# A change to a kernel

A Trainium2 kernel in raw Bass. Each change is traced through the code before it is run; then its result is given, and at the end why.

## The inputs

From the reference program:

~~~python
D_MODEL = 2048
BATCH = 1
SEQ = 256
DEPTH = 2
GRID_W = 64
CTX_LEN = 256
D_MIX = D_MODEL
D_CONV = D_MIX // 4
D_ATTN = D_MIX // 2
D_POOL = D_MIX // 4
N_HEADS = 8
V_DIM = D_ATTN // N_HEADS
QK_DIM = V_DIM // 2
ATTN_SCALE = QK_DIM ** -0.5
Q_BLOCK = 128
CONV_W = 3
POOL_WINDOWS = (2, 4, 8, 16)
N_POOL_GROUPS = 4
POOL_GROUP = D_POOL // N_POOL_GROUPS
ROPE_THETA = 10000.0
LN_EPS = 1e-5
RMS_EPS = 1e-5
DEEPNORM_ALPHA = (2 * DEPTH) ** 0.25
DEEPNORM_BETA = (8 * DEPTH) ** -0.25
SPLIT_SIZES = (D_CONV, D_CONV, D_CONV, D_CONV, D_ATTN, D_ATTN, D_ATTN, D_ATTN, D_POOL, D_POOL)
SPLIT_POINTS = tuple(int(s) for s in np.cumsum(SPLIT_SIZES)[:-1])
D_IN = sum(SPLIT_SIZES)
ATT_K_OFF = 4 * D_CONV + D_ATTN
ATT_V_END = 4 * D_CONV + 3 * D_ATTN
DEPTH_2 = 1
HEAD_DIM = 128
N_HEADS_MOBA = D_MODEL // (2 * HEAD_DIM)
N_HEADS_FOX = D_MODEL // (2 * HEAD_DIM)
MOBA_WIDTH = N_HEADS_MOBA * HEAD_DIM
FOX_WIDTH = N_HEADS_FOX * HEAD_DIM
MOBA_BLOCK = 256
MOBA_TOPK = 3
def setup_inputs(seed=0):
    out = dict(first_inputs(seed))
    for name, value in second_inputs(seed + 1).items():
        if name != "x":
            out[name + "_2"] = value
    return out
def setup_inputs(seed=0):
    import zlib
    import numpy as np
    out = dict(_drawn_inputs(seed))
    spreads = {}
    factors = {'ctx': 2.933,
     'b_mod': 5.718,
     'lam_q1': 8.0,
     'lam_k1': 8.0,
     'lam_q2': 8.0,
     'lam_k2': 8.0,
     'subln_g': 8.0,
     'pool_scale': 8.0,
     'norm_mix_g_2': 5.645,
     'norm_mlp_g_2': 3.241,
     'norm_final_g_2': 2.764}
    for name, (base, spread) in spreads.items():
        noise = np.random.default_rng([zlib.crc32(name.encode()), seed]).standard_normal(out[name].shape)
        drawn = base * np.exp(spread * noise) if base else spread * noise
        out[name] = __import__('jax').numpy.asarray(drawn.astype(out[name].dtype))
    for name, factor in factors.items():
        out[name] = (out[name] * factor).astype(out[name].dtype)
    return out
~~~

## The kernel

This version passes the check below. Parts that the changes do not touch are left out, as marked.

~~~python
import math
from contextlib import ExitStack
import numpy as np
import concourse.bass as bass
from concourse import mybir
F32 = mybir.dt.float32
F32R = mybir.dt.float32r
ALU = mybir.AluOpType
ACT = mybir.ActivationFunctionType
AX = mybir.AxisListType.X
P = 128
D = 2048
TOK = 256
WIDE = 2 * TOK
KT = D // P
LAYERS = 2
HEADS = 8
QK = 64
ALPHA = (2 * LAYERS) ** 0.25
# ... lines 20 to 30 left out
RAW_SLOTS = 4
SPLIT_SLOTS = 4
NMOD = 3 * D // P
# ... lines 34 to 41 left out
W_OUT0 = W_IN0 + 60
W_IN1 = W_OUT0 + 16
W_OUT1 = W_IN1 + 56
# ... lines 45 to 73 left out
    first, last = mods_before(turn), mods_before(turn + 1) - 1
# ... lines 75 to 81 left out
VEC_COLS = {}
# ... lines 83 to 91 left out
        self.engine, self.own, self.base, self.count, self.last = engine, own, 0, 0, None
    def inc_own(self, instruction):
        instruction.then_inc(self.own, 1)
        self.count += 1
        self.last = (self.own, self.base + self.count)
    def inc(self, instruction, semaphore, value):
        instruction.then_inc(semaphore, 1)
        self.last = (semaphore, value)
# ... lines 100 to 104 left out
        self.last = (self.own, self.base)
# ... lines 106 to 109 left out
        self.last = (self.own, self.base + self.count)
class Unit:
    def __init__(self, first, i=0, per=0, j=0):
        self.exact = (first, i, per, j)
        start = first + j
        assert per % RAW_SLOTS == 0 and (per == 0 or start >= AHEAD)
        self.fixed = start if per == 0 else None
        self.number = start + per * i
        place = weight_place(start)
        self.slot = place % RAW_SLOTS
        self.wave = place // RAW_SLOTS + per // RAW_SLOTS * i
        self.parity = start % 2
        self.bank = 0 if start < PAIRS else start % 2
        self.back = 1 if start <= PAIRS else 2
        self.taken = taken_before(start) + per * i
    def ahead(self, n):
        first, i, per, j = self.exact
        return Unit(first, i, per, j + n)
    def taken_as(self, number):
        self.taken = number
        return self
    def early(self, n):
        return self.fixed is not None and self.fixed < n
def two_blocks(nc, stream, tokens, cond, vectors, lam_in, pool_w, w_forget, rope, squares, tables, final_gain, out):
    ctx = ExitStack()
    with ctx:
# ... lines 136 to 154 left out
        res = place("res", [KT, WIDE])
# ... lines 156 to 181 left out
        mod = place("mod", [LAYERS * NMOD, 2])
# ... lines 183 to 187 left out
        tiny = place("tiny", [64])
# ... lines 189 to 199 left out
        eps_ln, eps_rms, one = (tiny[:, 8 + n:9 + n] for n in range(3))
# ... lines 201 to 221 left out
        x_res = [work[:, 2, :], work[:, 3, :]]
# ... lines 223 to 265 left out
        banks = [ctx.enter_context(nc.psum_tensor(f"bank{n}", [P, WIDE], F32)) for n in range(8)]
        gemm_bank, att = banks[0:2], banks[2:8]
# ... lines 268 to 287 left out
        half_used = sem("half_used")
        z_full = sem("z_full")
        z_used = sem("z_used")
# ... lines 291 to 315 left out
        xres_in = [sem(f"xres_in{n}") for n in range(2)]
# ... lines 317 to 365 left out
        act_own, dve_own, pool_own = sem("act_own"), sem("dve_own"), sem("pool_own")
# ... lines 367 to 376 left out
        SLOTS = len(IN_SLOTS)
# ... lines 378 to 386 left out
        def _(sp):
            def load(place, slot):
                sp.dma_start(raw[:, slot, :], stream[place]).then_inc(raw_full[slot], 16)
# ... lines 390 to 394 left out
            for place in range(PLACES + RAW_SLOTS):
                before = place - RAW_SLOTS
                if before in mod_at and mod_at[before] >= GATED:
                    sp.wait_ge(gate_used, mod_at[before] - GATED + 1)
# ... lines 399 to 406 left out
                elif before in mod_at:
                    sp.wait_ge(mod_mm, mod_at[before] + 1)
                elif before in weight_at:
                    sp.wait_ge(lo_done, 2 * weight_at[before] + 2)
# ... lines 411 to 436 left out
        def _(pool):
            own = InOrder(pool, pool_own)
            own.inc_own(pool.memset(pad_a[:], 0.0))
            def windows(l, g):
# ... lines 441 to 445 left out
                pool.wait_ge(z_used, Unit(W_IN[l] + V_UNITS[l] + SLOTS * g + 3).taken + 1)
# ... lines 447 to 502 left out
            for b in range(2):
                if b == 0:
                    pool.wait_ge(z_used, taken_before(W_OUT0))
                    pool.wait_ge(o_full, HEADS)
                pool.dma_start(x_res[b], tokens[:, b, :]).then_inc(xres_in[b], 16)
            with pool.Fori(0, KT // 2 - 1) as i:
                for b in range(2):
                    pool.wait_ge(z_used, taken_before(W_OUT0) + 2 * i + b + 1)
                    pool.dma_start(x_res[b], tokens[:, 2 * i + b + 2, :]).then_inc(xres_in[b], 16)
# ... lines 512 to 519 left out
        def _(act):
# ... lines 521 to 524 left out
            def round_half(unit, g):
                if g == 0:
                    act.wait_ge(raw_full[unit.slot], 16 * (unit.wave + 1))
                if not unit.early(2):
                    act.wait_ge(half_used, 2 * unit.number + g + 1 - SPLIT_SLOTS)
# ... lines 530 to 532 left out
            def take(unit, gain=None):
                act.wait_ge(half_used, 2 * unit.number + 2)
                if unit.fixed == PAIRS + 1:
                    act.wait_ge(mod_done, TURNS)
                elif not unit.early(V_UNITS[0] + 1):
                    act.wait_ge(z_used, unit.taken + 1 - unit.back)
# ... lines 539 to 541 left out
                else:
                    for s in range(2):
                        cols = slice(TOK * s, TOK * (s + 1))
# ... lines 545 to 547 left out
            def split(unit):
                round_half(unit, 0)
                round_half(unit, 1)
            def take_v(l, group, rows, used):
                act.wait_ge(half_used, used)
                for t in rows:
# ... lines 554 to 556 left out
                    else:
                        for n in range(2):
                            last = act.activation(v_heads(l, 4 + 2 * n, 2, t),
                                                  bank[:, TOK * n:TOK * (n + 1)].rearrange("p (h d) -> p h d", h=2), ACT.Copy)
                    own.inc(last, v_out, 8 * l + 4 * group + t + 1)
            def values(l):
                first = W_IN[l]
                if l == 0:
                    split(Unit(8))
                    take_v(0, 0, range(4), 16)
                    split(Unit(9))
                    take_v(0, 1, range(3), 16)
                    for n in range(10, 14):
                        split(Unit(n))
                    take_v(0, 1, range(3, 4), 24)
                    return
                split(Unit(first + 4))
                take_v(1, 0, range(4), 2 * first + 8)
                for n in range(5, 9):
                    split(Unit(first + n))
                split(Unit(first + 9))
                take_v(1, 1, range(4), 2 * first + 16)
            def slot(unit, gate=None, wide=True, after=None, last=False, gain=None, between=None, late=False, chain=None,
                     target=None):
                if not (last or between and late):
                    round_half(unit.ahead(2), 0)
                take(unit, gain)
                if chain:
                    chain()
                if between:
                    between()
                if gate is not None:
                    if wide:
                        own.wait_own()
                    else:
                        act.wait_ge(z_sum, gate - 16 + 1)
                    t = WIDE if wide else TOK
                    own.inc(act.activation(se[:, 0:t] if target is None else target, z[:, unit.bank, 0:t], ACT.Tanh, scale=0.5),
                               se_full, gate + 1)
                if not (last or between):
                    round_half(unit.ahead(2), 1)
                if after:
                    after()
            def take_mod(turn, b, row):
                act.wait_ge(mod_mm, mods_before(turn + 1))
                t = 2 * P if turn < KT else WIDE
                own.inc(act.activation(z[:, row, 0:t], gemm_bank[b][:, 0:t], ACT.Copy), modz_full, turn + 1)
            def round_even(k):
# ... lines 605 to 607 left out
                for s in range(2):
                    cols = slice(TOK * s, TOK * (s + 1))
                    last = act.activation(h_tmp[0][:, cols], res[:, k, cols], ACT.Identity,
                                          scale=mod[:, KT + k, s:s + 1], bias=mod[:, k, s:s + 1])
                own.inc_own(last)
                own.wait_own()
                act.activation(x[:, k, 0, :], h_tmp[0], ACT.Copy).then_inc(xhi_done, 1)
            act.wait_ge(cond_in, 16)
            act.activation(cond_e[:], cond_sb[:], ACT.Exp, scale=-1.0).then_inc(cond_exp, 1)
            for k in range(KT):
                take_mod(k, 0, 0)
                if k % 2 == 0:
                    if k:
                        split(Unit(k // 2))
                    act.wait_ge(mod_done, k + 1)
                    round_even(k)
                    if k == 0:
                        split(Unit(0))
                else:
                    act.wait_ge(h_odd, k // 2 + 1)
                    act.activation(x[:, k, 0, :], h_tmp[1], ACT.Copy).then_inc(xhi_done, 1)
            values(0)
            act.wait_ge(lam_sum, 1)
            for l in range(LAYERS):
                last = act.activation(tiny[:, 4 * l:4 * l + 2], tiny[:, 4 * l:4 * l + 2], ACT.Exp)
# ... lines 633 to 642 left out
            def late_tile(k):
                act.activation(x_late[:, k, 0, :], res[:, LATE[k], TOK:WIDE], ACT.Copy).then_inc(xhi_done, 1)
            def last_tiles(unit):
                act.wait_ge(ot_used, 8 + 7)
                late_tile(12)
                act.wait_ge(z_used, unit.taken)
                late_tile(13)
                act.wait_ge(z_used, unit.taken + 1)
                late_tile(14)
                round_half(unit.ahead(2), 1)
                act.wait_ge(ot_used, 8 + 8)
                late_tile(15)
            def layer_in(l):
                n_tiles = 4 if l == 0 else 2
                for unit, s, kind, p, half, wide in in_slots(l):
# ... lines 658 to 662 left out
                    def chain():
                        if kind in ("cu", "cg"):
                            n = 3 if l == 0 else 2
                            head = 2 * p + int(kind == "cg")
                            for c in range(n):
                                act.wait_ge(t_done, t_banks(l, head) + c + 1)
                                own.inc(act.activation(a_t[:, c, :], att[c][:, :], ACT.Copy),
# ... lines 670 to 681 left out
                    def after():
                        if kind in ("q", "k"):
# ... lines 684 to 686 left out
                            if l == 0:
                                act.activation((context_q if kind == "q" else context_k)[:], z[:, unit.bank, TOK:WIDE], ACT.Copy)
                            own.inc(act.activation(rounded, z[:, unit.bank, 0:TOK if kind == "q" else WIDE], ACT.Copy),
# ... lines 690 to 694 left out
                        if l == 0 and p == 3 and s in (8, 10):
                            y_tile(wide_tile(int(s == 10)), int(s == 10), slice(0, WIDE))
                        if l == 1 and p == 3 and 7 <= s <= 10:
                            if s == 7:
                                act.wait_ge(ot_used, 8 + 6)
                                act.wait_ge(z_used, unit.taken - 7)
# ... lines 701 to 705 left out
                    def rest_of_operand():
                        if l == 1:
                            round_half(unit.ahead(2), 0)
                            last_tiles(unit)
                            return
                        act.wait_ge(lo_done, 2 * W_OUT0 + 1)
                        for k in range(WIDE_FIRST, KT):
                            if k == 13:
                                act.wait_ge(y_all, 1)
                            y_tile(wide_tile(k), k, slice(0, WIDE))
                        round_half(unit.ahead(2), 1)
                    slot(unit, gate=gate, wide=wide, after=after, chain=chain if early else None,
                         between=rest_of_operand if p == 3 and s == SLOTS - 1 else None, late=l == 1)
            def rough_rsqrt(t, eps, n, variance, ready, value):
                act.activation(tiny[:, 61:62], one, ACT.Ln)
# ... lines 721 to 724 left out
            def square(l, k, b, unit=None):
# ... lines 726 to 728 left out
                else:
                    act.wait_ge(z_used, unit.taken + 1)
                if not isinstance(k, int):
                    act.wait_ge(csq_used, 16 * l + k - (1 if l else 0))
                elif l or k >= 2:
                    act.wait_ge(csq_used, 16 * l + k - 1)
                act.activation(squared[b][:, 0:t], res[:, k, 0:t], ACT.Square).then_inc(csq_full, 1)
            def plain_out(begin, turns):
                with act.Fori(0, turns) as i:
                    own.enter_loop(i, 0)
                    for j in range(4):
                        slot(Unit(begin, i, 4, j))
                    own.leave_loop(turns)
            def layer_out(l):
                for k in range(KT):
                    if k == KT - 1:
                        square(l, k - 1, 0)
                    slot(Unit([W_OUT0, W_OUT1][l] + k), gain=k if l == 0 else None)
                    if 0 < k < KT - 1:
                        square(l, k - 1, (k + 1) % 2)
            def norm(l, t):
                square(l, KT - 1, 1)
                if l == 0:
                    act.wait_ge(gate_sum, 1)
                    act.wait_ge(z_used, taken_before(W_IN1))
                    own.inc(act.activation(z[:, 1, :], gemm_bank[0][:, :], ACT.Copy), modz_full, TURNS + 1)
                for k in range(KT):
                    act.wait_ge(scaled, 16 * l + k + 1)
                    if l == 0:
                        h = work[:, k % 4, :]
                        if k >= 4:
                            act.wait_ge(x_full, 32 + k - 3)
                        for s in range(2):
                            cols = slice(TOK * s, TOK * (s + 1))
                            last = act.activation(h[:, cols], res[:, k, cols], ACT.Identity,
                                                  scale=mod[:, NMOD + KT + k, s:s + 1], bias=mod[:, NMOD + k, s:s + 1])
                        own.inc_own(last)
                        own.wait_own()
                        act.activation(x[:, k, 0, :], h, ACT.Copy).then_inc(xhi_done, 1)
                        if k == 7:
                            split(Unit(W_IN1 + 2))
                        if k == 12:
                            split(Unit(W_IN1 + 3))
                    else:
# ... lines 773 to 775 left out
                        act.activation(xs[:, k, 0, :], r, ACT.Copy, scale=vcol("norm_mix_g", k)).then_inc(xhi_done, 1)
# ... lines 777 to 779 left out
                        if k % 2 and k >= 7:
                            split(Unit(W_IN2 + 2 + (k - 7) // 2))
                if l == 1:
                    split(Unit(W_IN2 + 7))
            def y_tile(target, k, cols):
                act.activation(target[:, 0, 0:cols.stop - cols.start], res[:, k, cols], ACT.Copy).then_inc(xhi_done, 1)
# ... lines 786 to 794 left out
            act.activation(wf_hi[:], wf_raw[:], ACT.Copy).then_inc(f_hi, 1)
            norm(1, TOK)
            rough_rsqrt(TOK, eps_rms, 2, att[1], sq_used, KT + 1)
            split(Unit(W_IN2 + 8))
# ... lines 799 to 801 left out
            own.inc(act.activation(gate_rows, gate_rows, ACT.Ln, bias=one[0:HEADS, :]), f_exp, 1)
            def take_v2(group):
                act.wait_ge(half_used, 2 * (W_IN2 + (7 if group < 2 else 4 * group + 3)) + 2)
                for t in range(2):
                    own.inc(act.activation(res[:, 4 * group:4 * group + 4, TOK + P * t:TOK + P * (t + 1)],
                                              v2_banks[group][t][:, :].rearrange("p (h d) -> p h d", h=4), ACT.Copy,
                                              scale=mix_rms[:, t:t + 1]), v_out, 16 + 2 * group + t + 1)
            split(Unit(W_IN2 + 9))
# ... lines 810 to 812 left out
            for n in range(10, 14):
                split(Unit(W_IN2 + n))
            take_v2(2)
            for n in range(14, 18):
                split(Unit(W_IN2 + n))
# ... lines 818 to 827 left out
            for p in range(HEADS):
                for s, kind in enumerate(IN2_SLOTS):
                    unit = Unit(W_IN2 + V_UNITS2 + SLOTS2 * p + s)
                    def after():
                        if kind in ("ga0", "gb0"):
                            c = int(kind == "gb0")
                            act.wait_ge(t_done, TBANKS1 + 2 * p + c + 1)
                            own.inc(act.activation(a_t[:, c, 0:3 * P], att[2][:, 0:3 * P], ACT.Copy),
# ... lines 836 to 839 left out
                        if p == HEADS - 1 and k is not None:
                            y_tile(proj_tile(k), k, slice(TOK, WIDE))
                    def rest_of_operand():
                        act.wait_ge(lo_done, 2 * W_PROJ)
                        for k in range(PROJ_FIRST, KT):
                            if k == KT - 1:
                                act.wait_ge(y_all, 2)
                            y_tile(proj_tile(k), k, slice(TOK, WIDE))
                        round_half(unit.ahead(2), 1)
                    gate = 32 + 4 * p + s - 4 if s >= 4 else None
                    target = gates[:, KT * int(kind[1] == "b") + 2 * p + s % 2, :] if s >= 4 else None
                    slot(unit, gate=gate, wide=False, after=after, target=target,
                         between=rest_of_operand if p == HEADS - 1 and kind == "gb1" else None)
            with act.Fori(0, 4) as i:
                own.enter_loop(i, 0)
                for j in range(4):
                    unit = Unit(W_PROJ, i, 4, j)
                    round_half(unit.ahead(2), 0)
                    act.wait_ge(half_used, 2 * unit.number + 2)
                    act.wait_ge(z_used, unit.taken - 1)
                    act.activation(z_b[:, j % 2, :], att[j % 2][:, :], ACT.Copy, scale=0.5)
                    own.inc(act.activation(z[:, j % 2, :], gemm_bank[j % 2][:, :], ACT.Copy, scale=0.5),
                               z_full, unit.taken + 1)
                    round_half(unit.ahead(2), 1)
                    act.wait_ge(z_used, unit.taken + 1)
                    act.activation(out2_x[:, 0, 4 * i + j, :], res[:, 4 * i + j, TOK:WIDE], ACT.Copy).then_inc(xhi_done, 1)
                own.leave_loop(4)
            with act.Fori(0, 4) as i:
                own.enter_loop(i, 0)
                for j in range(4):
                    unit = Unit(W_OUT2, i, 4, j)
                    k = 4 * i + j
                    def after():
                        act.wait_ge(h_full, k + 1)
                        act.activation(mlp_x[:, k, 0, :], h_tmp[j % 2][:, 0:TOK], ACT.Copy).then_inc(xhi_done, 1)
                        square(2, k, j % 2, unit)
                    slot(unit, after=after)
                own.leave_loop(4)
            rough_rsqrt(TOK, eps_rms, 3, att[1], ms_done, 1)
            def up(first, c):
                with act.Fori(0, 4) as i:
                    own.enter_loop(i, 0)
                    for j in range(4):
                        unit = Unit(first, i, 4, j).taken_as(taken_before(W_MLP) + 16 * c + 4 * i + j)
                        k = 4 * i + j
                        def after():
                            act.wait_ge(h_full, 16 + 16 * c + k + 1)
                            act.activation(hidden[:, k, 0, :], h_tmp[0][:, 0:TOK], ACT.Copy).then_inc(xhi_done, 1)
                            if c == 0 and j % 2:
                                m = 2 * i + j // 2
                                act.wait_ge(turned, m + 1)
                                act.activation(res[:, bass.ds(m, 2, step=8), TOK:WIDE], halves(att[4 + j // 2][:, :]), ACT.Copy)\
                                   .then_inc(turned_in, 1)
                        slot(unit, after=after)
                    own.leave_loop(4)
            def split_ahead(unit):
                round_half(unit.ahead(2), 0)
                round_half(unit.ahead(2), 1)
# ... lines 898 to 904 left out
            def scale_out(t, pieces, full):
                act.wait_ge(token_done, t + 1)
                for n in pieces:
                    act.activation(by_token(t, n), by_token(t, n), ACT.Copy, scale=token_rstd[:, t:t + 1])\
# ... lines 909 to 933 left out
        def _(dve):
# ... lines 935 to 937 left out
            def ts(o, a, s1, op0, s2=None, op1=None):
                if op1 is None:
                    own.inc_own(dve.tensor_scalar(o, a, s1, None, op0))
                else:
                    own.inc_own(dve.tensor_scalar(o, a, s1, s2, op0, op1))
            def stt(o, a, s, b, op0, op1):
                own.inc_own(dve.scalar_tensor_tensor(out=o, in0=a, scalar=s, in1=b, op0=op0, op1=op1))
            def fence():
                own.inc_own(dve.memset(tiny[:, 60:61], 0.0))
                own.wait_own()
            def announce(semaphore, value):
                fence()
                own.inc(dve.memset(tiny[:, 62:63], 0.0), semaphore, value)
                own.wait_own()
            def rest_half(unit, g):
                dve.wait_ge(hi_done, 2 * unit.number + g + 1)
                n = 2 * unit.parity + g
# ... lines 955 to 968 stand in the diff
                    after()
                if not (last or between or apart):
                    rest_half(unit.ahead(2), 1)
                if tail:
                    tail()
            def stt_i(o, a, s, b, op0, op1):
                return dve.scalar_tensor_tensor(out=o, in0=a, scalar=s, in1=b, op0=op0, op1=op1)
            dve.memset(conv_in[:], 0.0)
            dve.memset(eps_ln, LN_EPS)
            dve.memset(eps_rms, RMS_EPS)
            dve.memset(cond_x[:], 0.0)
            own.inc_own(dve.memset(gate_ones[:], 0.0))
            own.wait_own()
            own.inc_own(dve.memset(gate_ones[:, 2 * (SHARE - 1):2 * SHARE - 1], 1.0))
            own.inc_own(dve.memset(one, 1.0))
            dve.wait_ge(cond_exp, 1)
            ts(cond_e[:], cond_e[:], 1.0, ALU.add)
# ... lines 986 to 993 left out
            for l in range(LAYERS):
                scales = VEC_COLS["b_mod"] + NMOD * l + KT
                ts(vec[:, scales:scales + KT], vec[:, scales:scales + KT], 1.0, ALU.add)
            halved = vec[:, VEC_COLS["pool_scale"]:VEC_COLS["pool_scale"] + 4 * LAYERS]
            ts(halved, halved, 0.5, ALU.mult)
            own.wait_own()
            def gate_products(k):
                place, group, q = mod_place(GATED + k), k // 4, k % 4
                dve.wait_ge(raw_full[place % RAW_SLOTS], 16 * (place // RAW_SLOTS + 1))
                for j in range(4):
# ... lines 1004 to 1007 left out
                    else:
                        own.wait_own()
                        last = stt_i(gate_acc[group], w, c, gate_acc[group], ALU.mult, ALU.add)
# ... lines 1011 to 1015 left out
            def share_products(d):
# ... lines 1017 to 1021 left out
                for s in range(2):
                    for j in range(4):
                        if s or j:
                            own.wait_own()
                        last = dve.scalar_tensor_tensor(out=z[:, 1, :], in0=raw[:, place % RAW_SLOTS, WIDE * j:WIDE * (j + 1)],
# ... lines 1027 to 1034 left out
                for s in range(2):
                    target = mod[:, m:m + 4, s]
                    start = vec[:, VEC_COLS["b_mod"] + m:VEC_COLS["b_mod"] + m + 4] if q == 0 else target
                    tt(target, part[:, :, s], start, ALU.add)
            def modulation(turn, b, places):
                dve.wait_ge(mod_sum, turn + 1)
                sums_at = gemm_bank[b][:, 0:8 * SHARE].rearrange("p (c g s) -> p g c s", c=4, s=2)
                for m, first, n, c, width in places:
                    for s in range(2):
                        target = mod[:, m:m + width * n, s].rearrange("p (g c) -> p g c", g=n)
                        bias = vec[:, VEC_COLS["b_mod"] + m:VEC_COLS["b_mod"] + m + width * n]
                        last = dve.tensor_tensor(target, sums_at[:, first:first + n, c:c + width, s],
# ... lines 1047 to 1058 left out
            def split(unit):
                rest_half(unit, 0)
                rest_half(unit, 1)
            def values(l):
                for n in range(W_IN[l] + 4 if l else 8, W_IN[l] + V_UNITS[l] + 2):
                    split(Unit(n))
            for k in range(KT):
                if k and k % 2 == 0:
                    split(Unit(k // 2))
                modulation(k, 0, [(k, 0, 1, 0, 1), (KT + k, 0, 1, 1, 1)])
                if k % 2:
# ... lines 1070 to 1073 left out
                    for s in range(2):
                        cols = slice(TOK * s, TOK * (s + 1))
                        last = dve.tensor_scalar(h_tmp[1][:, cols], res[:, k, cols], mod[:, KT + k, s:s + 1],
                                                 mod[:, k, s:s + 1], ALU.mult, ALU.add)
                    own.inc(last, h_odd, k // 2 + 1)
                rest_x(0, k, h_tmp[k % 2], x, WIDE)
                if k == 0:
                    split(Unit(0))
# ... lines 1082 to 1089 left out
            for l in range(LAYERS):
                last = dve.reduce_sum(tiny[:, 4 * l:4 * l + 2],
# ... lines 1092 to 1094 left out
            for l in range(LAYERS):
                tt(tiny[:, 4 * l + 2:4 * l + 3], tiny[:, 4 * l + 1:4 * l + 2], tiny[:, 4 * l:4 * l + 1], ALU.subtract)
                own.wait_own()
                ts(tiny[:, 4 * l + 3:4 * l + 4], tiny[:, 4 * l + 2:4 * l + 3], -LAM_INIT[l], ALU.add)
                ts(vcol("subln_g", l), vcol("subln_g", l), 0.5 * (1.0 - LAM_INIT[l]), ALU.mult)
# ... lines 1100 to 1103 left out
            def layer_in(l):
                n_tiles = 4 if l == 0 else 2
                ycols = slice(0, WIDE) if l == 0 else slice(TOK, WIDE)
# ... lines 1107 to 1110 left out
                for unit, s, kind, p, half, wide in in_slots(l):
# ... lines 1112 to 1125 left out
                    def epilogue(zz):
# ... lines 1127 to 1134 left out
                        if kind in ("q", "k"):
                            count = qk_count(l, h, kind)
                            target, cols = (q_x, slice(0, TOK)) if kind == "q" else (k_x, slice(0, WIDE))
# ... lines 1138 to 1146 left out
                            return dve.tensor_tensor(target[:, 1, :], zz[:, cols], target[:, 0, :].bitcast(F32), ALU.subtract)
                        if kind == "ag":
                            dve.wait_ge(se_full, gate + 1)
                            return stt_i(res[:, 4 * p + half, ycols], se[:, 0:t_y], 1.0, zt, ALU.add, ALU.mult)
# ... lines 1151 to 1153 left out
                        if kind == "cc":
# ... lines 1155 to 1157 left out
                            ts(seq(y), conv_in[:, 0:nseq, 0:TOK], w[0], ALU.mult)
# ... lines 1159 to 1161 left out
                            return stt_i(seq(y), conv_in[:, 0:nseq, 2:TOK + 2], w[2], seq(y), ALU.mult, ALU.add)
                        if kind == "cb":
                            return dve.tensor_tensor(y, y, zt, ALU.mult)
                        if kind == "cg":
                            twice_silu(zt)
                            own.wait_own()
                            return stt_i(y, se[:, 0:t_y], 0.5, y, ALU.mult, ALU.mult)
# ... lines 1169 to 1176 left out
                        return stt_i(y, att[5][:, 0:t_y], vcol("pool_scale", 4 * l + p), se[:, 0:t_y],
                                     ALU.mult, ALU.mult)
                    def before():
                        if s in (3, 8):
                            h = 2 * p + int(s == 8)
                            for t in range(n_tiles):
# ... lines 1183 to 1186 left out
                                ts(probs(t, 0), probs(t, 0), inv[:, 2 * t:2 * t + 1], ALU.mult)
                                own.wait_own()
                                own.inc(stt_i(probs(t, 0), probs(t, 1), inv[:, 2 * t + 1:2 * t + 2], probs(t, 0),
                                                 ALU.mult, ALU.add), a_full, tiles(l, h) + t + 1)
                    def after():
# ... lines 1192 to 1204 left out
                        elif s in (6, 11):
# ... lines 1206 to 1209 left out
                            own.inc(stt_i(y, att[4][:, 0:t_y], vcol("subln_g", l), y, ALU.mult, ALU.mult), ot_used, hh + 1)
# ... lines 1211 to 1215 left out
                    def tail():
# ... lines 1217 to 1219 left out
                    if l == 0 and unit.fixed in TURN_ENDS:
                        inner = before
                        def before():
                            later_modulation(KT + TURN_ENDS.index(unit.fixed))
                            inner()
                    first_tiles = None
                    if l == 0 and p == 3 and s == SLOTS - 1:
                        def first_tiles():
                            for k in range(WIDE_FIRST, 8):
                                wide_rest(k)
                    elif l == 1 and p == 3 and s == SLOTS - 1:
                        def first_tiles():
                            pass
                    slot(unit, epilogue, before, after, between=first_tiles, late=l == 1, tail=tail)
                    if l == 0 and unit.fixed + 2 in BESIDE_DVE:
                        share_products(BESIDE_DVE.index(unit.fixed + 2))
                if l == 0:
# ... lines 1237 to 1242 stand in the diff
                    tt(zz[:, 0:TOK], zz[:, 0:TOK], zz[:, TOK:WIDE], ALU.add)
                    own.wait_own()
                    r = res[:, k, 0:TOK]
                    return stt_i(r, zz[:, 0:TOK], mod[:, NMOD + 2 * KT + k, 0:1], r, ALU.mult, ALU.add)
                return epilogue
            def centre(l, k):
                t = WIDE if l == 0 else TOK
                own.wait_own()
                own.inc(stt_i(res[:, k, 0:t], att[0][:, 0:t], -float(KT), res[:, k, 0:t], ALU.mult, ALU.add),
                        cen_done, 16 * l + k + 1)
                if k == KT - 1:
                    return
# ... lines 1255 to 1263 left out
                for a in (total, total_sq):
                    own.inc_own(dve.memset(a, 0.0))
            def layer_out(l):
                own.wait_own()
                clear_sums()
                for k in range(KT):
                    def before():
                        if l == 1:
                            r = res[:, k, 0:TOK]
                            ts(r, r, vcol("ln_g", k), ALU.mult, vcol("ln_b", k), ALU.add)
                        if k >= 2:
                            add_square(l, k - 2, k % 2)
# ... lines 1276 to 1281 stand in the diff
                            centre(l, 0)
                        if k:
                            centre(l, k)
                        if l == 0 and k == 7:
                            fold_affine()
# ... lines 1287 to 1293 stand in the diff
                    own.wait_own()
                    r = res[:, k, 0:TOK]
                    return dve.tensor_tensor(r, r, zz[:, 0:TOK], ALU.add)
                return epilogue
            def finish_rsqrt(t, eps, n, variance=att[1], target=rstd):
                dve.wait_ge(lnx_done, n - 1)
                tt(newton[:, 0:t], rstd[:, 0:t], rstd[:, 0:t], ALU.mult)
                own.wait_own()
                stt(newton[:, 0:t], variance[:, 0:t], eps, newton[:, 0:t], ALU.add, ALU.mult)
                own.wait_own()
                ts(newton[:, 0:t], newton[:, 0:t], -0.5, ALU.mult, 1.5, ALU.add)
                own.wait_own()
                tt(target[:, 0:t], rstd[:, 0:t], newton[:, 0:t], ALU.mult)
                own.wait_own()
            def norm(l, t):
# ... lines 1309 to 1319 left out
                own.inc(stt_i(norm_var[:, 0:n], square_cols, LN_EPS, norm_var[:, 0:n], ALU.add, ALU.subtract), var_full, l + 1)
                own.inc(dve.memset(tiny[:, 62:63], 0.0), csq_used, 16 * l + KT)
                def minus(k):
                    tt(res[:, k, 0:t], res[:, k, 0:t], mean, ALU.subtract)
                def rest(k):
# ... lines 1325 to 1328 left out
                    own.inc(stt_i(xs[:, k, 1, :], res[:, k, 0:TOK], vcol("norm_mix_g", k),
# ... lines 1330 to 1338 left out
                for k in range(KT):
# ... lines 1340 to 1349 left out
                    if l == 0 and k == 7:
                        split(Unit(W_IN1 + 2))
                    if l == 0 and k == 12:
                        split(Unit(W_IN1 + 3))
# ... lines 1354 to 1356 left out
                    if l == 1 and k % 2 and k >= 7:
                        split(Unit(W_IN2 + 2 + (k - 7) // 2))
                for k in range(KT - 2, KT):
                    rest(k)
                if l == 1:
                    split(Unit(W_IN2 + 7))
            def fold_affine():
                gain, bias = (vec[:, VEC_COLS[v]:VEC_COLS[v] + KT] for v in ("ln_g", "ln_b"))
                own.wait_own()
                for s in range(2):
                    shift, scale = (mod[:, NMOD + c * KT:NMOD + (c + 1) * KT, s] for c in range(2))
# ... lines 1368 to 1370 left out
                    tt(scale, scale, gain, ALU.mult)
                own.wait_own()
                ts(gain, gain, ALPHA, ALU.mult)
                ts(bias, bias, ALPHA, ALU.mult)
# ... lines 1375 to 1377 left out
            rest_half(Unit(W_OUT0 + 1), 1)
# ... lines 1379 to 1384 left out
            for g in range(2):
                rest_half(Unit(W_OUT1 + 1), g)
# ... lines 1387 to 1391 left out
            own.inc(dve.memset(tiny[:, 62:63], 0.0), mix_ready, 1)
            split(Unit(W_IN2 + 8))
# ... lines 1394 to 1400 left out
            ts(log_rows, log_rows, vcol("b_forget", 0)[0:HEADS, :], ALU.add)
            own.wait_own()
            ts(gate_rows, log_rows, -1.0, ALU.mult)
# ... lines 1404 to 1406 left out
            ts(log_rows, log_rows, 0.0, ALU.min)
# ... lines 1408 to 1410 left out
            split(Unit(W_IN2 + 9))
            dve.wait_ge(mix_mm, 1)
            own.inc(dve.tensor_copy(mix_rms, att[1][:, TOK:TOK + 2]), mix_in, 1)
            ts(vec[:, VEC_COLS["slope"]:VEC_COLS["slope"] + HEADS], vec[:, VEC_COLS["slope"]:VEC_COLS["slope"] + HEADS],
               1.0 / HEAD_SCALE, ALU.mult)
            for n in range(10, 18):
                split(Unit(W_IN2 + n))
# ... lines 1418 to 1420 left out
            for p in range(HEADS):
                for s, kind in enumerate(IN2_SLOTS):
# ... lines 1423 to 1425 left out
                    def epilogue(zz):
                        zt = zz[:, 0:TOK]
                        cols = slice(TOK * c, TOK * (c + 1))
                        tt(zt, zt, zz[:, TOK:WIDE], ALU.add)
                        own.wait_own()
                        if kind[0] in "qk":
                            target = q_t if kind[0] == "q" else k_t
                            return dve.tensor_tensor(target[:, cols], zt, rms_mix, ALU.mult)
                        own.inc(dve.tensor_tensor(zt, zt, rms_mix, ALU.mult), z_sum, gate - 16 + 1)
                        dve.wait_ge(se_full, gate + 1)
                        return dve.memset(tiny[:, 61:62], 0.0)
                    def before():
# ... lines 1438 to 1454 left out
                        elif kind == "ga0":
                            dve.wait_ge(f_cum, p + 1)
                            ts(cum_f[:], att[4][:, TOK + 2:TOK + 4], 1.0 / HEAD_SCALE, ALU.mult)
                        elif kind == "gb0":
                            take_output(p, 0)
                    def after():
# ... lines 1461 to 1493 left out
                    slot(unit, epilogue, before, after,
                         between=rest_of_operand if p == HEADS - 1 and kind == "gb1" else None)
            with dve.Fori(0, 4) as i:
                own.enter_loop(i, STEPS["proj"])
                for j in range(4):
                    unit = Unit(W_PROJ, i, 4, j)
                    k = 4 * i + j
                    def epilogue(zz):
# ... lines 1502 to 1513 left out
            with dve.Fori(0, 4) as i:
                own.enter_loop(i, STEPS["out2"])
                for j in range(4):
                    k = 4 * i + j
                    def after():
# ... lines 1519 to 1529 left out
            def take_last(t, unit):
                dve.wait_ge(half_used, 2 * unit.number + 2)
# ... lines 1532 to 1538 left out
            def take_down(c, n, b, unit):
                dve.wait_ge(half_used, 2 * unit.number + 2)
# ... lines 1541 to 1549 left out
            for c in range(4):
                def up(unit, k):
                    def epilogue(zz):
# ... lines 1553 to 1558 left out
                    def after():
# ... lines 1560 to 1627 left out
        def _(pe):
            def product(unit, mode, phase, operand, halfway=None):
                bank = gemm_bank[unit.bank]
                tile = operand if callable(operand) else lambda k: operand[:, k]
                for g in range(2):
                    pe.wait_ge(lo_done, 2 * unit.number + g + 1)
                    if g == 0:
                        if unit.fixed == PAIRS + 1:
                            pe.wait_ge(mod_done, TURNS)
                        elif not unit.early(V_UNITS[0] + 1):
                            pe.wait_ge(z_full, unit.taken + 1 - unit.back)
# ... lines 1639 to 1657 left out
                    else:
                        apart = mode == "pair"
# ... lines 1660 to 1669 left out
                    ins.then_inc(half_used, 1)
            def value_half(unit, g, begin, to, phase, operand, ready=None, also=None, rows_of=None):
                pe.wait_ge(lo_done, 2 * unit.number + g + 1)
# ... lines 1673 to 1701 left out
                ins.then_inc(half_used, 1)
# ... lines 1703 to 1744 left out
            def value_tile(k, group, rows_of):
                unit, g = Unit(k // 2), k % 2
                pe.wait_ge(lo_done, 2 * unit.number + g + 1)
# ... lines 1748 to 1755 left out
                if group == 1:
                    ins.then_inc(half_used, 1)
# ... lines 1758 to 1801 left out
            def layer_in(l):
# ... lines 1803 to 1805 left out
                for unit, s, kind, p, half, wide in in_slots(l):
                    halfway = mod_beside(unit.fixed) if l == 0 else None
                    product(unit, "wide" if wide else "narrow", 2 * l, x, halfway)
                    if kind == "ag":
                        h = 2 * p + half
                        pe.wait_ge(z_used, unit.taken)
# ... lines 1812 to 1869 left out
            def pivot(l, t):
                pe.wait_ge(z_used, taken_before([W_OUT0, W_OUT1][l]) + 1)
                pe.matmul(att[0][:, 0:t], mean_w[:], res[:, 0, 0:t], start=True, stop=True).then_inc(pivot_done, 1)
            def means(l, t):
# ... lines 1874 to 1890 left out
                if l == 0:
                    pe.wait_ge(gate_used, KT)
                    pe.wait_ge(z_full, Unit(W_OUT0 + 14).taken + 1)
# ... lines 1894 to 1945 left out
            for p in range(HEADS):
                for s, kind in enumerate(IN2_SLOTS):
                    unit = Unit(W_IN2 + V_UNITS2 + SLOTS2 * p + s)
                    product(unit, "narrow", 4, xs)
                    if kind == "ka":
                        pe.wait_ge(f_full, 1)
                        pe.wait_ge(v_out, 16 + 8)
                        pe.wait_ge(z_used, unit.taken)
# ... lines 1954 to 1971 left out
                    if kind in ("qb", "ga0"):
                        c = int(kind == "ga0")
                        pe.wait_ge(z_used, unit.taken)
# ... lines 1975 to 1987 left out
                    elif kind in ("ga1", "gb1"):
                        c = int(kind == "gb1")
                        pe.wait_ge(at_full, TBANKS1 + 2 * p + c + 1)
                        pe.wait_ge(z_used, unit.taken)
# ... lines 1992 to 1998 left out
            def turn(m, b):
                pe.wait_ge(z_used, taken_before(W_OUT2) + 16)
# ... lines 2001 to 2010 left out
            def by_tokens(c, unit, q, b, tokens=range(2)):
                for g in range(2):
                    pe.wait_ge(lo_done, 2 * unit.number + g + 1)
# ... lines 2014 to 2025 left out
                    ins.then_inc(half_used, 1)
# ... lines 2027 to 2150 left out
    both = np.concatenate([a["x"][0], a["ctx"][0]], 0)
# ... lines 2152 to 2170 left out
~~~

## The check

Each version is built for the chip and then run in the instruction-level simulator with its race detector on. The run must end, and the outputs must be finite and agree with the reference within bounds. A version can fail by a data race, a semaphore race, a deadlock, NaN or inf, wrong values, a read of memory that it has not written, or a refusal by the build. The simulator fills memory that was never written with NaN and refuses most reads of bytes that still belong to an earlier tile. The race detector takes semaphore waits and drains, with what follows from them, as order. Queue order serves between TensorE's matmuls and transposes, except in the row-tile case below; on another engine it does not order a compute instruction's write after an earlier compute instruction's read, whatever the distance. It also counts as data races, when nothing orders them, two engines on one PSUM bank and 32-partition quadrant, reads included; two matmuls from different row tiles of one tiling mode into one bank and quadrant; and two Pool instructions in which different Q7 cores both read or both write the same 16 partitions, the cores being counted from each operand's start partition. A wait on an engine's compute instruction covers its earlier compute instructions. Most reads of SBUF or PSUM bytes last written under another tensor's name are refused, padding included.

## Change 1, to the kernel above

~~~diff
--- before.py
+++ after.py
@@ -955,14 +955,17 @@
                 own.inc(dve.tensor_tensor(w_lo[:, n, :], raw[:, unit.slot, g * HALF:(g + 1) * HALF],
                                              w_hi[:, n, :].bitcast(F32), ALU.subtract),
                            lo_done, 2 * unit.number + g + 1)
-            def slot(unit, epilogue, before=None, after=None, last=False, between=None, late=False, tail=None, apart=False):
+            def slot(unit, epilogue, before=None, after=None, last=False, between=None, late=False, tail=None, apart=False, direct=False):
                 if not (last or between and late or apart):
                     rest_half(unit.ahead(2), 0)
                 if before:
                     before()
                 if between:
                     between()
-                dve.wait_ge(z_full, unit.taken + 1)
+                if direct:
+                    dve.wait_ge(half_used, 2 * unit.number + 2)
+                else:
+                    dve.wait_ge(z_full, unit.taken + 1)
                 own.wait_own()
                 own.inc(epilogue(z[:, unit.bank, :]), z_used, unit.taken + 1)
                 if after:
@@ -1237,6 +1240,14 @@
                     announce(y_all, 1)
             def residual(l, k, b, loaded):
                 def epilogue(zz):
+                    if l == 0 and k == KT - 1:
+                        for s in range(2):
+                            cols = slice(TOK * s, TOK * (s + 1))
+                            last = stt_i(res[:, k, cols], gemm_bank[1][:, cols], mod[:, 2 * KT + k, s:s + 1], x_res[b][:, cols],
+                                         ALU.mult, ALU.add)
+                            if s == 0:
+                                own.inc_own(last)
+                        return last
                     if l == 0:
                         dve.wait_ge(xres_in[b], 16 * loaded)
                         return stt_i(res[:, k, :], x_res[b], ALPHA, zz, ALU.mult, ALU.add)
@@ -1276,6 +1287,9 @@
                         if k == KT - 1:
                             add_square(l, k - 1, 0)
                             announce(sum_full, l + 1)
+                            if l == 0:
+                                dve.wait_ge(xres_in[k % 2], 16 * (k // 2 + 1))
+                                ts(x_res[k % 2], x_res[k % 2], ALPHA, ALU.mult)
                     def after():
                         if k == 1:
                             dve.wait_ge(pivot_done, l + 1)
@@ -1287,7 +1301,7 @@
                     if l == 0:
                         gate_products(k)
                     slot(Unit([W_OUT0, W_OUT1][l] + k), residual(l, k, k % 2, k // 2 + 1), before, after,
-                         apart=l == 1 and k == KT - 1)
+                         apart=l == 1 and k == KT - 1, direct=l == 0 and k == KT - 1)
             def add(k):
                 def epilogue(zz):
                     tt(zz[:, 0:TOK], zz[:, 0:TOK], zz[:, TOK:WIDE], ALU.add)
~~~

### Trace

1. The diff by hunk. All of it is inside the Vector engine's function.
   - Hunk 1: `slot` gains `direct`. When it is set, `dve.wait_ge(z_full, unit.taken + 1)` becomes `dve.wait_ge(half_used, 2 * unit.number + 2)`.
   - Hunk 2: in `residual`, for `l == 0 and k == KT - 1`, the epilogue reads `gemm_bank[1]`, `mod[:, 2 * KT + 15, s:s + 1]` and `x_res[b]`. It writes `res[:, 15, :]` in two 256-column halves.
   - Hunk 3: `before` for k = 15 waits on `xres_in[1]` and scales `x_res[1]` by `ALPHA` in place.
   - Hunk 4: `direct=True` is passed for layer 0, k = 15 only.
   - No hunk touches the Scalar, Tensor or Pool functions.

2. Arithmetic of the new path. Formerly the Scalar engine evacuated the bank with a gain (`slot(..., gain=k if l == 0 else None)`) into `z`, and the Vector engine formed `ALPHA * x_res + zz`. The new form is `(bank * mod) + (ALPHA * x_res)`, per half s with scale column s. The value agrees up to rounding, provided `gemm_bank[1]` holds the product. Nothing else is applied in the printed lines; the body of the gain branch, after `cols = slice(TOK * s, TOK * (s + 1))`, is left out.

3. Which bank does unit W_OUT0 + 15 use? `self.bank = 0 if start < PAIRS else start % 2`. `W_OUT0 = W_IN0 + 60`, so the parity is that of W_IN0 + 75, which is 1 if W_IN0 is even. The definition of W_IN0 is left out. `st.wait_ge(z_full, Unit(W_OUT0 + 14).taken + 1)` on the Tensor engine (written with `pe`), together with the Scalar engine's later read of `gemm_bank[0]` in `norm(0)`, fits unit 14 in bank 0 and unit 15 in bank 1. The literal 1 agrees.

4. Hunk 3, the x_res load. For k = 15, `k % 2` is 1 and the wait is 16 * (7 + 1) = 128 on `xres_in[1]`. Pool issues one load for b = 1 before its loop and seven inside (`Fori(0, KT // 2 - 1)`, i = 0..6), eight in total, so 128 is the last count. The last one, i = 6, b = 1, loads `tokens[:, 15, :]`, which is the needed tile. No later load goes into `x_res[1]` from this loop, so the in-place scaling is not overwritten by it.

5. Is the scaled `x_res[1]` visible to the epilogue? `ts` is `own.inc_own(...)`, and `slot` runs `own.wait_own()` after the new wait and before `epilogue(...)`. The read after write has its semaphore wait. The earlier reader of the tile before the load was the epilogue of k = 13, whose `z_used` increment Pool waits for.

6. Operands. `stt_i` takes in0 from PSUM, a [P, 1] scalar from SBUF, and in1 from SBUF. The Trainium skill's PSUM page allows one PSUM tensor input to a VectorE instruction, and this has one. Output is fp32 in SBUF. The first half is counted by `own.inc_own(last)`; the second is returned and carries `z_used`, whose wait covers the earlier half. The halves write disjoint columns.

7. The semaphore `half_used`. The Tensor engine raises it in order, twice per unit (`ins.then_inc(half_used, 1)`), and the wait is for 2 * number + 2, when both halves of unit 15 are done. So matmul write to Vector read is ordered, and other Vector code already waits on it (`take_last`). It cannot hang: the Scalar engine waits for the same count.

8. What does the Scalar engine do for this unit now? Its `layer_out` is unchanged: for k = 15 it runs `square(0, 14, 0)`, then `slot(Unit(W_OUT0 + 15), gain=15)`. That calls `take`, which begins `act.wait_ge(half_used, 2 * unit.number + 2)` and then waits `z_used` for `unit.taken + 1 - unit.back`, back = 2, so `unit.taken - 1`. Then it evacuates the bank into `z[:, 1, :]`. The old Vector wait on `z_full` at `unit.taken + 1` could only be met through this evacuation, so the read exists in the passing version and remains after the change.

9. Is there any order between this Scalar read of `gemm_bank[1]` and the new Vector reads? Scalar before Vector: the Vector engine needs a wait on something the Scalar engine signals at or after `take` of unit 15. Its waits there, besides that of `add_square(0, 13, 1)` for the square of tile 13, which is earlier still, are:
   - `half_used`, from the Tensor engine;
   - `xres_in[1]`, from Pool;
   - whatever `add_square(0, 14, 0)` waits for, which is the square of tile 14, issued on the Scalar engine before `slot` for k = 15;
   - `gate_products(15)`, which waits `raw_full`;
   - `own.wait_own()`, its own count.

   The removed `z_full` wait was the one that gave this order. `rest_half(unit.ahead(2), 0)` waits for `hi_done` of unit 17, half 0, whose `round_half` stands before `take` in the Scalar slot. The second half's `rest_half` comes after the epilogue, so it does not help.

10. Vector before Scalar: `take` would need a wait on `z_used` at `unit.taken + 1`, but it waits only for `unit.taken - 1`, which is the epilogue of k = 13. `half_used` says nothing of the Vector engine's epilogue of k = 15. Neither direction is ordered.

11. Does reading against reading matter? Both streams touch all 128 partitions of one bank. The PSUM page counts ScalarE-read against VectorE-read on one bank and quadrant as a collision, with wrong data for the readers, and the check counts it as a data race, reads included. Both engines are in fact released by the same `half_used` increment, so they meet closely in time as well.

12. Remaining places. `z[:, 1, :]` is still written by the Scalar engine, and the Vector engine no longer reads it here. The later `z[:, 1, :]` write in `norm(0)` is the Scalar engine's own and follows `modz_full`. The next Tensor write to bank 1 belongs to layer 1's input, whose operand depends on `norm(0)` and hence on this epilogue. `mod` columns for layer 0's gate were already being read by the Scalar engine at k = 0, so they are complete. No second fault shows.

13. Weighing. Values, counts and legality hold, and no wait lacks its increment. The unordered pair of reads of `gemm_bank[1]` is present on every schedule, since the Scalar evacuation was left in while the only wait behind it was removed. The forecast is a data race on that PSUM bank. One correction to step 3: the quoted wait is `pe.wait_ge(z_full, Unit(W_OUT0 + 14).taken + 1)`.

Verdict before the run: it fails with a data race (chance of passing: 4 in 100).

### Result

The version failed with a data race.

~~~text
PsumBankConflict: PSUM bank conflict (core 0): DVE READ(bank1) and the earlier Activation READ(bank1) both use PSUM bank 1, partitions 0-31, and nothing orders them: the earlier instruction is Activation instruction #502 and engine DVE is only synchronized with Activation instructions through #500.
Prior Instruction I-1908 : ACT Activation out=[dt.float32@z_59_set+768:[[1024, 128], [1, 256]]] in=[dt.float32@bank1_set+256:[[512, 128], [1, 256]], 0, dt.float32@mod_83_set+95:[[192, 128], [1, 1]], 0] func=ActivationFunctionType.Copy  update:S[z_full]++1
Current Instruction I-7125 : DVE TensorScalarPtr wait:S[dve_own]>=534 out=[dt.float32@res_58_set+7680:[[8192, 128], [1, 256]]] in=[dt.float32@bank1_set:[[512, 128], [1, 256]], dt.float32@mod_83_set+94:[[192, 128], [1, 1]], dt.float32@work_68_set+1536:[[3072, 128], [1, 256]]] op0=AluOpType.mult reverse0=False op1=AluOpType.add reverse1=False apply_transpose=False is_tensor_scalar_addr=False is_scalar_tensor_tensor=True is_tensor_tensor_scan=False negate_second_output=False  update:S[dve_own]++1
~~~

## Trying a fix

Steps 8 to 10 found it: Activation #502 is the second half of the gain evacuation of `bank1`, the prior read. The DVE `TensorScalarPtr` reads the same bank, synchronized only through Activation #500. The repair drops that evacuation but keeps its `z_full` count.

~~~diff
--- before.py
+++ after.py
@@ -532,4 +532,9 @@
                            hi_done, 2 * unit.number + g + 1)
             def take(unit, gain=None):
+                if gain == KT - 1:
+                    act.wait_ge(z_used, unit.taken + 1)
+                    own.inc(act.activation(z[:, unit.bank, 0:1], one, ACT.Copy), z_full, unit.taken + 1)
+                    own.wait_own()
+                    return
                 act.wait_ge(half_used, 2 * unit.number + 2)
                 if unit.fixed == PAIRS + 1:
~~~

The Scalar engine no longer reads bank 1 for this unit, so the Vector engine reads it directly and alone. One small copy after `z_used` keeps the `z_full` total, and now releases the bank after the Vector reads. No cycle shows: `square(0, 14, 0)` and the first `round_half` precede the wait. The own wait orders the later `z[:, 1, :]` write. The risk is a left-out line that relied on the removed order. Chance of passing: 87 in 100.

The patched version passed the check.

The run confirms the patched version, which was not run on a chip: with the Scalar evacuation gone, no fault was left for the check to report. It cures the fault and keeps the direct read. It gives up some overlap: the Scalar engine rounds the second half of unit W_OUT0 + 17 only after the Vector epilogue. The run did not test whether `own.wait_own()` is needed. No other printed place passes `direct`.

## Why change 1 failed

The rule that decides the case is that two engines may not use one PSUM bank and 32-partition quadrant unordered, reads included. It stands in the check's text and in the Trainium skill's PSUM page. Before the change, `dve.wait_ge(z_full, unit.taken + 1)` put the Vector epilogue after the Scalar reads, and that epilogue read `z`, not the bank. On a chip (not run) overlapping reads raise `PSUM_COLLISION` and mostly return wrong data, and that data would enter `res`.

The trace in hindsight. The verdict was right and by the real cause: steps 8 to 11 decide it and hold. The count `unit.taken - 1` recounts correctly, as do 128 on `xres_in[1]` and Pool's eight loads.

Step 12 is false in "follows `modz_full`": that write in `norm` itself raises `modz_full` to `TURNS + 1`, after waits on `gate_sum` and `z_used`. Step 12 also infers from the k = 0 read that all `mod` columns are complete; k = 0 reads column 32, not 47, so this was a guess. Step 3's "`st.wait_ge`" is `pe.wait_ge`, as step 13 corrected.

Step 3 left the parity of W_IN0 open; the message settles that both engines read bank 1. The patched version bears out step 12's "No second fault shows", as far as the check reaches.

To carry over. When a consumer is changed to read a PSUM bank directly instead of the copy another engine makes, check whether that engine's read of the bank is still issued and whether the removed wait on the copy was the only order between the two.
